# Two transformer blocks mixing several attention kinds, memory cross-attention and MLPs

A Trainium2 kernel in raw Bass, and a series of changes to it. Each change is traced through the code, then its result is given.

SP streams weight units into the four-slot `raw` ring. ScalarE rounds each unit into `w_hi`, VectorE puts the remainder in `w_lo`, and PE multiplies the high and low parts in three products per unit. PE writes each output block into one of two slots of `acc`, and VectorE takes it out and raises `block_taken`, which lets PE reuse the slot. Attention runs in `attend`, a step-skewed pipeline: scores go to `acc`, ScalarE takes exponentials, PE transposes through `pt` and forms outputs in `po`. RMS norms add squares on VectorE under `sums_ready`, fold four chunks into one with `fold_squares`, and let PE sum over partitions in `token_sums`, which raises `sums_done`. Every order between engines is a counted semaphore wait, with Python tallies keeping the counts on each side.

## The inputs

The reference program's inputs, by name, type and shape:

~~~text
x: float32 [1, 256, 2048]
mem: float32 [1, 256, 2048]
positions: int32 [1, 256]
g_mix: float32 [1, 2048]
w_in: float32 [1, 2048, 3904]
g_q_lat: float32 [1, 512]
w_uq: float32 [1, 512, 1536]
g_kv_lat: float32 [1, 256]
w_ukv: float32 [1, 256, 2048]
lambda_q1: float32 [1, 128]
lambda_k1: float32 [1, 128]
lambda_q2: float32 [1, 128]
lambda_k2: float32 [1, 128]
g_diff_sub: float32 [1, 256]
w_out: float32 [1, 2048, 2048]
g_xattn: float32 [1, 2048]
g_mem: float32 [1, 2048]
w_xq: float32 [1, 2048, 512]
w_xk: float32 [1, 2048, 512]
w_xv: float32 [1, 2048, 512]
w_xo: float32 [1, 512, 2048]
g_ffn: float32 [1, 2048]
w_gate: float32 [1, 2048, 5632]
w_up: float32 [1, 2048, 5632]
w_down: float32 [1, 5632, 2048]
g_final: float32 [2048]
p_2: float32 [1, 1, 256, 256]
g_mix_2: float32 [1, 2048]
w_in_2: float32 [1, 2048, 7168]
q_norm_2: float32 [1, 128]
k_norm_2: float32 [1, 128]
g_ret_2: float32 [1, 1024]
w_o_2: float32 [1, 2048, 2048]
g_ffn_2: float32 [1, 2048]
w_gate_2: float32 [1, 2048, 5632]
w_up_2: float32 [1, 2048, 5632]
w_down_2: float32 [1, 5632, 2048]
g_ple_2: float32 [1, 2048]
w_ple_gate_2: float32 [1, 2048, 2048]
b_ple_gate_2: float32 [1, 2048]
w_ple_proj_2: float32 [1, 256, 2048]
~~~

## The kernel

This version passes the check below. Parts that the changes do not touch are left out, as marked.

~~~python
from contextlib import ExitStack, contextmanager
import numpy as np
import concourse.bass as bass
from concourse import mybir
F32 = mybir.dt.float32
F32R = mybir.dt.float32r
I32 = mybir.dt.int32
ALU = mybir.AluOpType
ACT = mybir.ActivationFunctionType
AX = mybir.AxisListType
P = 128
T = 256
TT = T // P
D = 2048
KC = D // P
CB = 4
NB = CB * P
UK = 2
UE = UK * NB
RING = 4
MLA_H, NOPE, ROPE, Q_LAT, KV_LAT = 8, 128, 64, 512, 256
DIFF_H = 4
X_H = 4
A_H = R_H = 8
HID = 5632
PLE = 256
GROUPS = (4, 4, 3)
assert sum(GROUPS) * NB == HID and max(GROUPS) * CB <= KC
LAMBDA_INIT = 0.8 - 0.6 * 1.0
EPS = 1e-6
EPS_DIFF = 1e-5
NEG = -1e30
BCOLS = CB * T
VECTORS = (("g_mix", KC), ("g_q_lat", Q_LAT // P), ("g_kv_lat", KV_LAT // P), ("g_xattn", KC), ("g_mem", KC),
# ... lines 35 to 37 left out
VCOL = {}
for _name, _n in VECTORS:
    VCOL[_name] = sum(n for m, n in VECTORS[:len(VCOL)])
VN = sum(n for _, n in VECTORS)
VCOL["g_both"] = VN
THETA = 10000.0
ROUNDER = 1.5 * 2.0 ** 23
TWO_PI_1 = 6.28125
TWO_PI_2 = round((2 * np.pi - TWO_PI_1) * 2 ** 20) / 2 ** 20
TWO_PI_PARTS = (TWO_PI_1, TWO_PI_2, float(2 * np.pi - TWO_PI_1 - TWO_PI_2))
PI_IN = 3.1415925
C_IDENT, C_MASK, C_FREQ, C_N = 0, P, 2 * P, 2 * P + 4
U_IN = (Q_LAT + 512 + 3 * 1024) // NB * (KC // UK)
U_UQ = 3 * (Q_LAT // P // UK)
U_UKV = 4 * (KV_LAT // P // UK)
U_X = KC // UK
U_RES = D // NB * (KC // UK)
U_XO = D // NB * (CB // UK)
U_MLP = 2 * sum(GROUPS) * (KC // UK) + sum(D // NB * g * CB // UK for g in GROUPS)
U_IN2 = 14 * (KC // UK)
U_PLE = D // NB * (PLE // P // UK)
UNITS = U_IN + U_UQ + U_UKV + 2 * U_X + U_RES + U_X + U_XO + U_MLP + U_IN2 + U_RES + U_MLP + U_PLE + U_RES
AT_MEM = U_IN + U_UQ + U_UKV + RING
AT_DECAY = AT_MEM - RING + 2 * U_X + U_RES + U_X + U_XO + U_MLP + U_IN2 + RING
AT_P = AT_DECAY
N_MEM, N_DECAY, N_P = D * T // P // UE, R_H // 2, 1
RAWS = UNITS + N_MEM + N_DECAY + N_P
# ... lines 65 to 67 left out
    def add(self, n=1):
        self.fixed += n
        return self.value()
    def value(self, back=0):
        if self.turn is None:
            return self.fixed - back
        return self.turn * self.per + (self.fixed - back)
@contextmanager
def turns(engine, n, counts):
    start = {tally: tally.fixed for tally in counts}
    with engine.Fori(0, n) as turn:
        for tally, per in counts.items():
            tally.turn, tally.per = turn, per
        yield turn
    for tally, per in counts.items():
        assert tally.fixed - start[tally] == per, (tally.fixed - start[tally], per)
        tally.fixed += (n - 1) * per
        tally.turn = None
FIRST_JOBS = [("diff", h) for h in range(DIFF_H)] + [("mla", h) for h in range(MLA_H)]
CROSS_JOBS = [("cross", h) for h in range(X_H)]
SECOND_JOBS = [("ret", h) for h in range(R_H)] + [("moba", h) for h in range(A_H)]
JOBS = FIRST_JOBS + CROSS_JOBS + SECOND_JOBS
SCALE = {"mla": (NOPE + ROPE) ** -0.5, "diff": P ** -0.5, "cross": P ** -0.5, "moba": P ** -0.5}
def slot_of(n):
    return (n + (n < len(FIRST_JOBS))) % 2
def nth(n, kinds):
    return sum(kind in kinds for kind, _ in JOBS[:n + 1])
SOFT = ("diff", "mla", "cross", "moba")
KEPT = ("diff", "ret")
SPLIT = ("mla", "cross", "moba")
def outputs_at(n0, n_jobs, step):
    return [n for n in range(n0, n0 + n_jobs) if n - n0 + (1 if JOBS[n][0] == "ret" else 3) == step]
def two_blocks(nc: bass.Bass, stream, x_in, vectors, consts, tables, positions, out):
    with ExitStack() as ctx:
        def sb(name, shape, dt=F32):
            return ctx.enter_context(nc.sbuf_tensor(name, shape, dt))
        def sem(name):
            return ctx.enter_context(nc.semaphore(name))
# ... lines 106 to 129 left out
        acc = ctx.enter_context(nc.psum_tensor("acc", [P, 2, BCOLS], F32))
        pt = ctx.enter_context(nc.psum_tensor("pt", [P, 2, 2 * T], F32))
        po = ctx.enter_context(nc.psum_tensor("po", [P, 2, 2 * T], F32))
# ... lines 133 to 170 left out
        def chunks(t, first, n=CB):
            return t[:, first * T:(first + n) * T]
        def block_of(t, b):
            return t[:, bass.ds(b * BCOLS, BCOLS)]
# ... lines 175 to 178 left out
        def gain(name, c):
            return vec[:, bass.ds(c + VCOL[name], 1)]
# ... lines 181 to 186 left out
        DQ, DK, DV, QN, QR, KN, MV, KR = 0, 8, 16, 24, 32, 36, 44, 52
        XK, XV, XQ = 0, 4, 8
        AQ, AK, AV, RQ, RK, RV, RG = 0, 8, 16, 24, 32, 40, 48
        PP = 0
        NU = KC // UK
        NBD = D // NB
        ROTATED_FIRST, ROTATED_SECOND = 6, 8 + 2
        block = ctx.enter_context(nc.Block())
        @block.sync
        def _(sp):
# ... lines 197 to 207 left out
            with sp.Fori(0, RAWS // RING - 1) as i:
                for s in range(RING):
                    sp.wait_ge(raw_read, i * RING + (s + 1))
                    load(i * RING + (RING + s), s)
            for r in range(RAWS // RING * RING, RAWS):
                sp.wait_ge(raw_read, r - RING + 1)
                load(r, r % RING)
            for b in range(NBD):
                sp.wait_ge(out_ready, b + 1)
                sp.dma_start(block_of(out, b), block_of(x, b)).then_inc(out_stored, 16)
            sp.wait_ge(out_stored, 16 * NBD)
        @block.gpsimd
        def _(pool):
# ... lines 221 to 225 left out
        @block.tensor
        def _(pe):
            units, blocks, operands, seen, tiles, means, rotated, spreads = (Tally() for _ in range(8))
            job = [0]
            norm, mix = (norm_hi, norm_lo), (mix_hi, mix_lo)
            def unit_split():
                u = units.fixed - 1
                extra = (u >= AT_MEM) * N_MEM + (u >= AT_DECAY) * N_DECAY + (u >= AT_P) * N_P
                return units.value() + extra
            def one_block(n_units, act, k0=0, token_major=False, need=None, mid=None, mid_at=5):
                mids = mid if isinstance(mid, dict) else {mid_at: mid} if mid else {}
                act_hi, act_lo = act
                blocks.add()
                slot = (blocks.fixed - 1) % 2
                if blocks.fixed > 2:
                    pe.wait_ge(block_taken, blocks.value(2))
                for ki in range(n_units):
                    units.add()
                    s = (units.fixed - 1) % RING
                    pe.wait_ge(raw_read, unit_split())
                    if need:
                        pe.wait_ge(*need(ki))
                    for c in range(TT if token_major else CB):
                        for kk in range(UK):
                            k = k0 + ki * UK + kk
                            clear = ki == 0 and kk == 0 and (token_major or c % 2 == 0)
                            if token_major:
                                order = ((w_hi, act_hi), (w_lo, act_hi), (w_hi, act_lo))
                            else:
                                order = ((w_hi, act_hi), (w_hi, act_lo), (w_lo, act_hi))
                            for i, (w, a) in enumerate(order):
                                if token_major:
                                    last = pe.matmul(acc[:, slot, c * NB:(c + 1) * NB],
                                                     a[:, k * T + c * P:k * T + (c + 1) * P],
                                                     w[:, s, kk * NB:(kk + 1) * NB], start=clear and i == 0,
                                                     stop=ki == n_units - 1, skip_group_check=True)
                                else:
                                    last = pe.matmul(acc[:, slot, c * T:(c + 1) * T],
                                                     w[:, s, kk * NB + c * P:kk * NB + (c + 1) * P],
                                                     a[:, k * T:(k + 1) * T], start=clear and i == 0,
                                                     stop=ki == n_units - 1, skip_group_check=True)
                    last.then_inc(w_used, 1)
                    if ki in mids:
                        mids[ki]()
# ... lines 270 to 276 left out
            def means_read():
                if means.fixed:
                    pe.wait_ge(ms_ready, means.fixed)
            def token_sums(src, n, ready=None, bank=0, both=False):
                if bank == 0:
                    means_read()
                released(job[0] - 1)
                released(job[0] - 2)
                if ready:
                    pe.wait_ge(*ready)
                for c in range(n):
                    last = pe.matmul(po[:, bank, 0:T], ones[:, :], src[:, c * T:(c + 1) * T],
                              start=c == 0, stop=c == n - 1, skip_group_check=True)
                for t in range(TT if both else 0):
                    for c in range(n):
                        last = pe.matmul(po[:, bank, T + t:T + t + 1], src[:, c * T + t * P:c * T + (t + 1) * P],
                                         ones[:, 0:1], start=False, stop=c == n - 1, skip_group_check=True)
                last.then_inc(sums_done, 1)
                means.add()
            def added_sums(both=False, src=tmp_c):
                return lambda: token_sums(src, 1, (sums_ready, seen.add(NBD + 1)), both=both)
            def tile_sums(n, both=False):
                return lambda: token_sums(tmp_c, n, (tile_squares, tiles.add()), both=both)
            def transposed_read():
                means_read()
                if job[0]:
                    pe.wait_ge(probsT_ready, nth(transposed[0], SOFT))
            def head_sums(src, per=1):
                pe.wait_ge(tile_squares, tiles.add())
                transposed_read()
                for h in range(4):
                    for t in range(TT):
                        for c in range(per):
                            at = (h * per + c) * T + t * P
                            last = pe.matmul(pt[:, 0, h * TT + t:h * TT + t + 1], src[:, at:at + P], ones[:, 0:1],
                                             start=h == 0 and t == 0 and c == 0, stop=c == per - 1,
                                             skip_group_check=True)
                last.then_inc(sums_done, 1)
                means.add()
            def spread():
                pe.wait_ge(inverse_ready, spreads.add())
                transposed_read()
# ... lines 319 to 327 left out
            def operand_need(base):
                return lambda ki: (operand_ready, base + ki * UK // CB + 1)
            def residual(n_units, act, need=None, mid=None, peel=False):
                if mid or peel:
                    one_block(n_units, act, need=need, mid=mid)
                    one_block(n_units, act)
                with turns(pe, NBD // 2 - bool(mid or peel), {units: 2 * n_units, blocks: 2}):
                    for _ in range(2):
                        one_block(n_units, act, need=None if mid or peel else need)
            def mlp(need):
                for g, n in enumerate(GROUPS):
                    if g == 0:
                        one_block(NU, norm, need=need, mid=added_sums())
                        one_block(NU, norm)
                    with turns(pe, n - (g == 0), {units: 2 * NU, blocks: 2}):
                        one_block(NU, norm)
                        one_block(NU, norm)
                    down = operand_need(operands.fixed)
                    operands.add(n)
                    nd = n * CB // UK
                    with turns(pe, NBD // 2, {units: 2 * nd, blocks: 2}):
                        for _ in range(2):
                            one_block(nd, mix, need=down)
            def scores(n):
                kind, h = JOBS[n]
                slot = slot_of(n)
                if n >= 2:
                    if JOBS[n - 2][0] == "ret":
                        pe.wait_ge(decayed_ready, nth(n - 2, ("ret",)))
                    else:
                        pe.wait_ge(exp_ready, nth(n - 2, SOFT))
                if kind == "ret":
                    for kk in range(TT):
# ... lines 361 to 414 left out
            def first_scores():
                assert slot_of(job[0]) == blocks.fixed % 2
                pe.wait_ge(block_taken, blocks.fixed - 1)
                pe.wait_ge(heads_ready, rotated.fixed)
                scores(job[0])
            def attend(n_jobs, at=None, after=None, started=False):
                n0 = job[0]
                pe.wait_ge(block_taken, blocks.fixed)
                for i in range(n_jobs + 3):
                    if started <= i < n_jobs:
                        scores(n0 + i)
                    if at and i in at:
                        at[i]()
                    if 2 <= i < n_jobs + 2:
                        transposes(n0 + i - 2)
                    for n in outputs_at(n0, n_jobs, i):
                        values(n)
                    if after and i in after:
                        after[i]()
# ... lines 434 to 441 left out
            operands.add(NBD + 2)
            for _ in range(2):
                one_block(Q_LAT // P // UK, mix, need=lambda ki: (operand_ready, NBD + 2))
            for i in range(4):
                one_block(1, mix, k0=CB, token_major=i >= 2)
            one_block(Q_LAT // P // UK, mix)
            rotated.add(ROTATED_FIRST)
            one_block(NU, norm, token_major=True)
            one_block(NU, norm, token_major=True, mid=first_scores, mid_at=3)
            attend(len(FIRST_JOBS), {7: lambda: head_sums(chunks(heads, DK, 8), 2), 9: spread}, started=True)
            one_block(NU, norm, need=lambda ki: (raw_read, AT_MEM + ki * UK // CB + 1),
                      mid=added_sums(True, chunks(heads, DV)))
            one_block(NU, norm, token_major=True)
            operands.add(1)
            pe.wait_ge(operand_ready, operands.fixed)
            pe.wait_ge(head_split, MLA_H)
            residual(NU, mix)
            one_block(NU, norm, need=operand_need(operands.fixed), mid=added_sums())
            operands.add(NBD)
            attend(len(CROSS_JOBS))
            residual(CB // UK, mix, need=lambda ki: (head_split, MLA_H + UK * (ki + 1)))
# ... lines 463 to 477 left out
            one_block(NU, norm)
            one_block(NU, norm)
            one_block(NU, norm, token_major=True)
            one_block(NU, norm, token_major=True, mid=first_scores)
            def embedding():
                pe.wait_ge(exp_ready, nth(len(JOBS), SOFT))
                one_block(1, norm, need=lambda ki: (raw_read, AT_P + N_MEM + N_DECAY + N_P))
            last_step = len(SECOND_JOBS) + 2
            attend(len(SECOND_JOBS), {5: lambda: head_sums(chunks(heads, RK)), 7: spread,
                                      9: lambda: head_sums(chunks(heads, RK + 4)), 11: spread},
                   {last_step - 2: embedding, last_step - 1: embedding, last_step: embedding}, started=True)
            embedding()
            operands.add(2)
            pe.wait_ge(operand_ready, operands.fixed)
            pe.wait_ge(head_split, nth(len(JOBS), SPLIT))
            residual(NU, mix, peel=True)
            need = operand_need(operands.fixed)
            operands.add(NBD)
            mlp(need)
            residual(NU, norm, need=operand_need(operands.fixed), mid=added_sums())
            assert units.fixed == UNITS
        @block.scalar
        def _(act):
            raws, units, taken, rows, means, nmaxs = (Tally() for _ in range(6))
            job = [0]
            def take_raw():
                raws.add()
                at = raws.fixed - 1
                turn = at // RING + 1
                if raws.turn is not None:
                    turn = raws.turn * (raws.per // RING) + turn
                act.wait_ge(raw_landed[at % RING], turn * 16)
                return raw[:, at % RING, :]
            def split(n):
                for _ in range(n):
                    if units.turn is None and units.fixed == UNITS:
                        return
                    src = take_raw()
                    units.add()
                    if units.fixed > RING:
                        act.wait_ge(w_used, units.value(RING))
                    act.activation(w_hi[:, (units.fixed - 1) % RING, :], src, ACT.Copy).then_inc(w_hi_ready, 1)
            def roots(r):
                act.wait_ge(ms_ready, means.add())
                act.activation(r, r, ACT.Sqrt).then_inc(root_ready, 1)
            def split_with_root(r):
                split(NU - 2)
                roots(r)
                split(2)
            def wait_taken(n=1):
                act.wait_ge(block_taken, taken.add(n))
            def wait_rows():
                act.wait_ge(rows_ready, rows.add())
            def hi_gained(src, dst, b, name, n=CB):
                for c in range(n):
                    last = act.activation(dst[:, bass.ds(b * BCOLS + c * T, T)], src[:, c * T:(c + 1) * T], ACT.Copy,
                                          scale=gain(name, b * CB + c))
                last.then_inc(hi_ready, 1)
            def squares(src, dst=tmp_a[:, :]):
                act.activation(dst, src, ACT.Square).then_inc(squares_ready, 1)
            def swap(half):
                for a in range(0, P, 2 * half):
                    act.activation(tmp_b[a:a + half, :], tmp_a[a + half:a + 2 * half, :], ACT.Copy)
                    last = act.activation(tmp_b[a + half:a + 2 * half, :], tmp_a[a:a + half, :], ACT.Copy)
                last.then_inc(swap_ready, 1)
            def residual_block(b, name):
                wait_taken()
                squares(block_of(x, b))
                hi_gained(block_of(x, b), norm_hi, b, name)
            def residual(n_units, name, peel=0):
                for b in range(peel):
                    split(n_units)
                    residual_block(b, name)
                with turns(act, (NBD - peel) // 2, {units: 2 * n_units, raws: 2 * n_units, taken: 2}) as i:
                    for j in range(2):
                        split(n_units)
                        residual_block(i * 2 + (j + peel), name)
            def mlp(last_gain):
                def pair(i, first=False):
                    if first:
                        split_with_root(r_main[:, 0:T])
                    else:
                        split(NU)
                    wait_taken()
                    act.activation(tmp_b[:, :], tmp_a[:, :], ACT.Sigmoid).then_inc(func_ready, 1)
                    split(NU)
                    taken.add()
                    wait_rows()
                    act.activation(block_of(mix_hi, i), tmp_b[:, :], ACT.Copy).then_inc(hi_ready, 1)
                for g, n in enumerate(GROUPS):
                    nd = n * CB // UK
# ... lines 569 to 579 left out
                    else:
                        for b in range(NBD):
# ... lines 582 to 584 left out
                            for c in range(CB):
                                last = act.activation(chunks(tmp_d, c, 1), chunks(x, b * CB + c, 1), ACT.Square,
                                                      scale=gain("g_final", b * CB + c))
                            last.then_inc(squares_ready, 1)
                            hi_gained(block_of(x, b), norm_hi, b, "g_both")
            def exps(n):
                kind, h = JOBS[n]
                if kind == "ret":
                    return
                if n >= 3 and JOBS[n - 3][0] in SOFT:
                    act.wait_ge(trans_done, nth(n - 3, SOFT))
                act.wait_ge(nmax_ready, nth(n, SOFT))
                prob = probs[n % 3]
                for i in range(2 * TT if kind == "diff" else TT):
                    width = (i + 1) * P if kind == "moba" else T
                    last = act.activation(prob[:, i * T:i * T + width], acc[:, slot_of(n), i * T:i * T + width], ACT.Exp,
                                          bias=nmax[:, n % 3, i:i + 1], scale=SCALE[kind],
                                          accum_out=rowsum[:, n % 3, i:i + 1])
                last.then_inc(exp_ready, 1)
            def copy_transposed(n):
                kind, h = JOBS[n]
# ... lines 606 to 626 left out
            def attend(n_jobs, at=None, started=False):
                n0 = job[0]
                for i in range(n_jobs + 3):
                    if 2 <= i < n_jobs + 2:
                        copy_transposed(n0 + i - 2)
                    if started <= i < n_jobs:
                        exps(n0 + i)
                    for n in outputs_at(n0, n_jobs, i):
                        keep(n)
                    if at and i in at:
                        at[i]()
                job[0] += n_jobs
            def head_squares(src, dst, kept):
                act.wait_ge(kept_ready, kept)
                act.activation(dst, src, ACT.Square).then_inc(tile_squares, 1)
            def wait_scaled():
                act.wait_ge(ms_ready, means.add())
            def head_hi(first, src, wait=wait_scaled):
                wait()
                act.activation(chunks(mix_hi, first, src.shape[1] // T), src, ACT.Copy).then_inc(kept_hi_ready, 1)
# ... lines 647 to 650 left out
            def start_squares(b):
                if b:
                    act.wait_ge(sums_ready, b)
                squares(block_of(x, b))
            for b in range(2):
# ... lines 656 to 667 left out
            wait_taken()
            act.activation(tmp_c[:, :], tmp_a[:, :], ACT.Square).then_inc(tile_squares, 1)
            hi_gained(tmp_a, mix_hi, 0, "g_q_lat")
            split(4)
# ... lines 672 to 676 left out
            wait_taken()
            act.activation(tmp_c[:, 0:2 * T], tmp_a[:, 0:2 * T], ACT.Square).then_inc(tile_squares, 1)
            for c in range(KV_LAT // P):
                last = act.activation(chunks(mix_hi, CB + c, 1), chunks(tmp_a, c, 1), ACT.Copy,
                                      scale=gain("g_kv_lat", c))
            last.then_inc(hi_ready, 1)
            split_with_root(r_kv[:, :])
            wait_taken()
# ... lines 685 to 691 left out
            split(2)
            wait_taken()
            swap(ROPE // 2)
            split(NU)
            taken.add(2)
            split(4)
            exps(0)
            split(4)
            def memory(m):
                src = take_raw()
                if m == 0:
                    wait_rows()
                else:
                    act.wait_ge(sums_ready, NBD + 1 + m)
                squares(src, chunks(heads, DV + CB))
                hi_gained(src, norm_hi, m, "g_mem")
            attend(len(FIRST_JOBS), {
                6: lambda: head_squares(chunks(heads, DQ, 8), chunks(heads, DK, 8), DIFF_H),
                7: lambda: roots(r_head[:, :]),
                10: lambda: head_hi(8, chunks(heads, DQ, 8)),
                11: lambda: memory(0), 12: lambda: memory(1), 13: lambda: memory(2), 14: lambda: memory(3)},
                   started=True)
            split_with_root(r_aux[:, :])
            taken.add(2)
            split(NU)
            residual(NU, "g_xattn")
            split_with_root(r_main[:, 0:T])
            taken.add()
            attend(len(CROSS_JOBS))
            residual(CB // UK, "g_ffn")
# ... lines 722 to 729 left out
            for b in range(4):
                wait_taken()
                act.activation(tmp_b[:, :], tmp_a[:, :], ACT.Square).then_inc(tile_squares, 1)
                split(2)
                roots(r_head[:, :])
# ... lines 735 to 744 left out
            for b in range(2):
                split(NU)
                wait_taken()
                act.activation(tmp_b[:, :], tmp_a[:, :], ACT.Sigmoid).then_inc(func_ready, 1)
            split(2 * NU)
            taken.add(2 + NBD)
            def embedding():
                src = take_raw()
                act.activation(norm_hi[:, 0:2 * T], src[:, 0:2 * T], ACT.Copy).then_inc(hi_ready, 1)
            raws.add(N_DECAY)
            ret_kept = DIFF_H + 4
# ... lines 756 to 778 left out
        def _(dve):
# ... lines 780 to 782 left out
            def link(ins):
                ins.then_inc(dve_done, 1)
                dve.wait_ge(dve_done, own.add())
            def next_raw():
                raws.add()
                return raw[:, (raws.fixed - 1) % RING, :]
            def split(n):
                for _ in range(n):
                    if units.turn is None and units.fixed == UNITS:
                        return
                    src = next_raw()
                    dve.wait_ge(w_hi_ready, units.add())
                    s = (units.fixed - 1) % RING
                    dve.tensor_tensor(w_lo[:, s, :], src, w_hi[:, s, :].bitcast(F32), ALU.subtract)\
                        .then_inc(raw_read, 1)
# ... lines 798 to 804 left out
            def take_scaled(n_units, dst, r):
                src = block_end(n_units)
                took(dve.tensor_tensor(by_chunk(dst), by_chunk(src), over_chunks(r[:, 0:T]), ALU.mult))
            def take_token_major(n_units, first, width, b, r):
                src = block_end(n_units)
                for t in range(TT):
                    at = first * T + t * width + b * NB
                    last = dve.tensor_scalar(heads[:, at:at + NB], src[:, t * NB:(t + 1) * NB],
                                             r[:, T + t:T + t + 1], None, ALU.mult)
                took(last)
            def take_added(n_units, b):
                src = block_end(n_units)
                took(dve.tensor_tensor(block_of(x, b), block_of(x, b), src, ALU.add))
# ... lines 818 to 824 left out
            def head_mean_squares(count, eps):
                mean_squares(r_head[:, :], pt[:, 0, 0:4 * TT], count, eps)
            def head_inverses(factor=None):
                dve.wait_ge(root_ready, roots_n.add())
                ins = dve.reciprocal(r_head[:, :], r_head[:, :])
                if factor is not None:
                    link(ins)
                    ins = dve.tensor_scalar(r_head[:, :], r_head[:, :], factor, None, ALU.mult)
                ins.then_inc(inverse_ready, 1)
            def scaled(ins):
                ins.then_inc(ms_ready, 1)
                dve.wait_ge(ms_ready, means.add())
            def token_norm(r, count, both=False):
                w = T + TT if both else T
                mean_squares(r[:, 0:w], po[:, 0, 0:w], count, EPS)
                root_ready_of(r[:, 0:w])
            def split_with_norm(r, count, both=False, late=0):
                split(NU - 2)
                token_norm(r, count, both)
                split(2 - late)
            def add_squares(src=tmp_a, dst=tmp_c):
                dve.wait_ge(squares_ready, squared.add())
                if added.fixed:
                    dve.wait_ge(sums_ready, added.value())
                dve.tensor_tensor(dst[:, :], dst[:, :], src[:, :], ALU.add).then_inc(sums_ready, 1)
                added.add()
            def fold_squares(sums):
                dve.wait_ge(sums_ready, added.value())
                link(dve.tensor_tensor(chunks(sums, 0, 2), chunks(sums, 0, 2), chunks(sums, 2, 2), ALU.add))
                dve.tensor_tensor(chunks(sums, 0, 1), chunks(sums, 0, 1), chunks(sums, 1, 1), ALU.add)\
                    .then_inc(sums_ready, 1)
                added.add()
            def low(dst, src, hi, done=operand_ready):
                dve.wait_ge(hi_ready, his.add())
                dve.tensor_tensor(dst, src, hi.bitcast(F32), ALU.subtract).then_inc(done, 1)
            def low_gained(src, dst, b, name, n=CB, first=0, done=operand_ready):
                dve.wait_ge(hi_ready, his.add())
                dst_hi, dst_lo = dst
                for c in range(n):
                    at = bass.ds(b * BCOLS + (first + c) * T, T)
                    last = dve.scalar_tensor_tensor(out=dst_lo[:, at], in0=src[:, c * T:(c + 1) * T],
                                                    scalar=gain(name, b * CB + c), in1=dst_hi[:, at].bitcast(F32),
                                                    op0=ALU.mult, op1=ALU.subtract)
                last.then_inc(done, 1)
            def rotate(dst, cos, sin):
                dve.tensor_tensor(by_chunk(dst), by_chunk(tmp_a[:, :]), over_chunks(cos), ALU.mult)
                dve.wait_ge(swap_ready, swaps.add())
                link(dve.tensor_tensor(by_chunk(tmp_b[:, :]), by_chunk(tmp_b[:, :]), over_chunks(sin), ALU.mult))
                dve.tensor_tensor(dst, dst, tmp_b[:, :], ALU.add).then_inc(heads_ready, 1)
            def clear_sums(*which):
                for t in which:
                    link(dve.memset(t[:, :], 0.0))
            def residual_block(n_units, b, name):
                split(n_units - 1)
                take_added(n_units, b)
                split(1)
                add_squares()
                low_gained(block_of(x, b), (norm_hi, norm_lo), b, name)
            def residual(n_units, name):
                clear_sums(tmp_c)
                with turns(dve, NBD // 2, {units: 2 * n_units, raws: 2 * n_units, ends: 2 * n_units, taken: 2,
                                           squared: 2, added: 2, his: 2}) as i:
                    for j in range(2):
                        residual_block(n_units, i * 2 + j, name)
                fold_squares(tmp_c)
            def mlp(last_gain):
                def pair(i, first=False):
                    if first:
                        split_with_norm(r_main, D)
                    else:
                        split(NU)
                    take_scaled(NU, tmp_a[:, :], r_main)
                    split(NU)
                    dve.wait_ge(func_ready, funcs.add())
                    link(dve.tensor_tensor(tmp_a[:, :], tmp_a[:, :], tmp_b[:, :], ALU.mult))
                    take_scaled(NU, tmp_b[:, :], r_main)
                    dve.tensor_tensor(tmp_b[:, :], tmp_b[:, :], tmp_a[:, :], ALU.mult).then_inc(rows_ready, 1)
                    dve.wait_ge(rows_ready, rows.add())
                    low(block_of(mix_lo, i), tmp_b[:, :], block_of(mix_hi, i))
                for g, n in enumerate(GROUPS):
# ... lines 905 to 914 left out
                                split(nd)
                                take_added(nd, i * 2 + j)
                    elif last_gain:
                        residual(nd, last_gain)
                    else:
                        clear_sums(tmp_c, tmp_b)
                        with turns(dve, NBD // 2, {units: 2 * nd, raws: 2 * nd, ends: 2 * nd, taken: 2, squared: 4,
                                                   added: 4, his: 2}) as i:
                            for j in range(2):
                                b = i * 2 + j
                                split(nd - 1)
                                take_added(nd, b)
                                split(1)
                                add_squares()
                                add_squares(tmp_d, tmp_b)
                                low_gained(block_of(x, b), (norm_hi, norm_lo), b, "g_both")
                        fold_squares(tmp_c)
                        fold_squares(tmp_b)
            def maxima(n):
                kind, h = JOBS[n]
                dve.wait_ge(scores_done, n + 1)
                s = acc[:, slot_of(n), :]
                if kind == "ret":
                    if h % 2 == 0:
                        src = next_raw()
                        at = raws.fixed - 1
                        dve.wait_ge(raw_landed[at % RING], 16 * (at // RING + 1))
# ... lines 942 to 967 left out
            def normalise(n):
                kind, h = JOBS[n]
                if kind == "ret":
                    return
                dve.wait_ge(exp_ready, nth(n, SOFT))
                prob = probs[n % 3]
                w = 2 * TT if kind == "diff" else TT
# ... lines 975 to 991 left out
            def split_head(n):
                kind, h = JOBS[n]
                if kind in SPLIT:
                    low(chunks(mix_lo, h, 1), po[:, n % 2, 0:T], chunks(mix_hi, h, 1), head_split)
            def attend(n_jobs, at=None, started=False):
                n0 = job[0]
                for i in range(n_jobs + 4):
                    if started <= i < n_jobs:
                        maxima(n0 + i)
                    if 1 + started <= i <= n_jobs:
                        normalise(n0 + i - 1)
                    for n in outputs_at(n0, n_jobs, i - 1):
                        split_head(n)
                    if at and i in at:
                        at[i]()
                job[0] += n_jobs
            def diff_scale():
                dve.wait_ge(sums_done, sums.add())
                for e in range(2):
                    o = chunks(heads, DQ, 8).rearrange("p (h e t) -> p e h t", h=DIFF_H, e=2)[:, e]
                    last = dve.scalar_tensor_tensor(out=o, in0=o, scalar=gain("g_diff_sub", e), in1=by_chunk(both_pt),
                                                    op0=ALU.mult, op1=ALU.mult)
                scaled(last)
            def ret_scale(half):
# ... lines 1016 to 1021 left out
                scaled(last)
                dve.tensor_tensor(o, o, g, ALU.mult).then_inc(rows_ready, 1)
                dve.wait_ge(rows_ready, rows.add())
            def kept_low(first, src):
                n = src.shape[1] // T
                dve.wait_ge(kept_hi_ready, kept_his.add())
                dve.tensor_tensor(chunks(mix_lo, first, n), src, chunks(mix_hi, first, n).bitcast(F32), ALU.subtract)\
                    .then_inc(operand_ready, 1)
# ... lines 1030 to 1036 left out
            dve.tensor_tensor(vec[:, VCOL["g_both"]:VCOL["g_both"] + KC], vec[:, VCOL["g_final"]:VCOL["g_final"] + KC],
                              vec[:, VCOL["g_mix_2"]:VCOL["g_mix_2"] + KC], ALU.mult)
            for b in range(2):
                low_gained(block_of(x, b), (norm_hi, norm_lo), b, "g_mix")
                split(2)
            for b in range(NBD):
                if b < 2:
                    low_gained(block_of(x, b + 2), (norm_hi, norm_lo), b + 2, "g_mix")
                add_squares()
                if b == NBD - 1:
                    fold_squares(tmp_c)
                split(1)
            dve.wait_ge(sums_done, sums.add())
            dve.tensor_copy(lam[:, 2:4], po[:, 1, 0:2]).then_inc(rows_ready, 1)
            dve.wait_ge(rows_ready, rows.add())
            dve.wait_ge(con_landed, 32)
            pos, angle, turn_n = heads[:, 0:T], heads[:, BCOLS:2 * BCOLS], heads[:, 2 * BCOLS:3 * BCOLS]
            link(dve.tensor_copy(pos, tmp_b[:, 0:T].bitcast(I32)))
            for i in range(4):
                last = dve.tensor_scalar(chunks(angle, i, 1), pos, con[:, C_FREQ + i // 2:C_FREQ + i // 2 + 1], None,
# ... lines 1057 to 1079 left out
            link(last)
            dve.tensor_scalar(tab[:, :], angle, PI_IN, -PI_IN, ALU.min, ALU.max).then_inc(rows_ready, 1)
            rows.add()
            split(2)
# ... lines 1084 to 1096 left out
            last.then_inc(heads_ready, 1)
            split_with_norm(r_kv, KV_LAT, True)
            take_scaled(NU, tmp_a[:, :], r_main)
            rotate(chunks(heads, DQ), cos_w, sin_w)
            for b in range(1, 4):
                split(NU)
                take_scaled(NU, tmp_a[:, :], r_main)
                rotate(chunks(heads, DQ + b * CB), cos_w, sin_w)
            for b in range(2):
                split(1)
                take_scaled(2, chunks(heads, QN + b * CB), r_aux)
                split(1)
            for b in range(2):
                split(1)
                take_scaled(1, chunks(heads, KN + b * CB), r_kv)
            for b in range(2):
                split(1)
                take_token_major(1, MV, 8 * P, b, r_kv)
            split(2)
            take_scaled(2, tmp_a[:, :], r_aux)
            rotate(chunks(heads, QR), cos_n, sin_n)
            split(NU)
            take_token_major(NU, DV, 8 * P, 0, r_main)
            split(4)
            maxima(0)
            split(2)
            normalise(0)
            split(1)
            take_token_major(NU, DV, 8 * P, 1, r_main)
            split(1)
            mem_sums, mem_squares = chunks(heads, DV), chunks(heads, DV + CB)
            def clear_memory_sums():
                dve.memset(mem_sums, 0.0).then_inc(rows_ready, 1)
                dve.wait_ge(rows_ready, rows.add())
            def memory(m):
                src = next_raw()
                add_squares(mem_squares, mem_sums)
                low_gained(src, (norm_hi, norm_lo), m, "g_mem", done=raw_read)
                if m == N_MEM - 1:
                    fold_squares(mem_sums)
            attend(len(FIRST_JOBS), {
                7: lambda: head_mean_squares(2 * P, EPS_DIFF),
                8: lambda: head_inverses(1.0 - LAMBDA_INIT),
                9: diff_scale,
                11: lambda: (kept_low(8, chunks(heads, DQ, 8)), clear_memory_sums()),
                12: lambda: memory(0), 13: lambda: memory(1), 14: lambda: memory(2), 15: lambda: memory(3)}, started=True)
            split_with_norm(r_aux, D, True)
            take_scaled(NU, chunks(heads, XK), r_aux)
            split(NU)
            take_token_major(NU, XV, 4 * P, 0, r_aux)
            residual(NU, "g_xattn")
            split_with_norm(r_main, D, late=1)
            take_scaled(NU, chunks(heads, XQ), r_main)
            split(1)
            attend(len(CROSS_JOBS))
# ... lines 1152 to 1159 left out
            link(dve.tensor_tensor(r_main[:, :], r_main[:, :], r_kv[:, :], ALU.mult))
            dve.tensor_scalar(r_main[:, :], r_main[:, :], EPS, None, ALU.add).then_inc(rows_ready, 1)
            dve.wait_ge(rows_ready, rows.add())
            split(2)
            root_ready_of(r_main[:, :])
# ... lines 1165 to 1211 left out
            def embedding(b):
                split(1)
                took(dve.tensor_copy(block_of(heads, PP // CB + b), block_end(1)))
# ... lines 1215 to 1287 left out
def vectors_of(a):
    return np.concatenate([np.asarray(a[name]).reshape(n, P).T for name, n in VECTORS], axis=1)
# ... lines 1290 to 1309 left out
def kernel(**inputs):
# ... lines 1311 to 1319 left out
    for name, value in arrays.items():
        arrays[name] = value = np.ascontiguousarray(value)
        aps.append(nc.dram_tensor(name, value.shape, mybir.dt.from_np(value.dtype), kind="ExternalInput").ap())
    out = nc.dram_tensor("out", (P, KC * T), F32, kind="ExternalOutput").ap()
# ... lines 1324 to 1327 left out
~~~

## The check

Each version is built for the chip and then run in the instruction-level simulator with its race detector on. The run must end, and the outputs must be finite and agree with the reference within bounds. A version can fail by a data race (a PSUM bank conflict among them), a semaphore race, a deadlock, NaN or inf, wrong values, a read of memory that it has not written, or a refusal by the build. The simulator fills memory that was never written with NaN and refuses most reads of bytes that still belong to an earlier tile.

## Change 1, to the kernel above

~~~diff
--- before.py
+++ after.py
@@ -232,14 +232,16 @@
                 u = units.fixed - 1
                 extra = (u >= AT_MEM) * N_MEM + (u >= AT_DECAY) * N_DECAY + (u >= AT_P) * N_P
                 return units.value() + extra
-            def one_block(n_units, act, k0=0, token_major=False, need=None, mid=None, mid_at=5):
+            def one_block(n_units, act, k0=0, token_major=False, need=None, mid=None, mid_at=5, part=None):
+                part = part or range(n_units)
                 mids = mid if isinstance(mid, dict) else {mid_at: mid} if mid else {}
                 act_hi, act_lo = act
-                blocks.add()
+                if part[0] == 0:
+                    blocks.add()
                 slot = (blocks.fixed - 1) % 2
-                if blocks.fixed > 2:
+                if part[0] == 0 and blocks.fixed > 2:
                     pe.wait_ge(block_taken, blocks.value(2))
-                for ki in range(n_units):
+                for ki in part:
                     units.add()
                     s = (units.fixed - 1) % RING
                     pe.wait_ge(raw_read, unit_split())
@@ -293,8 +295,8 @@
                                          ones[:, 0:1], start=False, stop=c == n - 1, skip_group_check=True)
                 last.then_inc(sums_done, 1)
                 means.add()
-            def added_sums(both=False, src=tmp_c):
-                return lambda: token_sums(src, 1, (sums_ready, seen.add(NBD + 1)), both=both)
+            def added_sums(both=False, src=tmp_c, n=NBD):
+                return lambda: token_sums(src, 1, (sums_ready, seen.add(n + 1)), both=both)
             def tile_sums(n, both=False):
                 return lambda: token_sums(tmp_c, n, (tile_squares, tiles.add()), both=both)
             def transposed_read():
@@ -448,9 +450,15 @@
             rotated.add(ROTATED_FIRST)
             one_block(NU, norm, token_major=True)
             one_block(NU, norm, token_major=True, mid=first_scores, mid_at=3)
-            attend(len(FIRST_JOBS), {7: lambda: head_sums(chunks(heads, DK, 8), 2), 9: spread}, started=True)
-            one_block(NU, norm, need=lambda ki: (raw_read, AT_MEM + ki * UK // CB + 1),
-                      mid=added_sums(True, chunks(heads, DV)))
+            def memory_keys(part, mid=None):
+                if part[0] == 0:
+                    pe.wait_ge(exp_ready, len(FIRST_JOBS))
+                one_block(NU, norm, need=lambda ki: (raw_read, AT_MEM + ki * UK // CB + 1), mid=mid, part=part)
+            last_step = len(FIRST_JOBS) + 2
+            attend(len(FIRST_JOBS), {7: lambda: head_sums(chunks(heads, DK, 8), 2), 9: spread},
+                   {last_step - 2: lambda: memory_keys(range(0, 1)), last_step - 1: lambda: memory_keys(range(1, 2))},
+                   started=True)
+            memory_keys(range(2, NU), added_sums(True, chunks(heads, DV), 2 * N_MEM - 1))
             one_block(NU, norm, token_major=True)
             operands.add(1)
             pe.wait_ge(operand_ready, operands.fixed)
@@ -533,8 +541,8 @@
                     last = act.activation(dst[:, bass.ds(b * BCOLS + c * T, T)], src[:, c * T:(c + 1) * T], ACT.Copy,
                                           scale=gain(name, b * CB + c))
                 last.then_inc(hi_ready, 1)
-            def squares(src, dst=tmp_a[:, :]):
-                act.activation(dst, src, ACT.Square).then_inc(squares_ready, 1)
+            def squares(src):
+                act.activation(tmp_a[:, :], src, ACT.Square).then_inc(squares_ready, 1)
             def swap(half):
                 for a in range(0, P, 2 * half):
                     act.activation(tmp_b[a:a + half, :], tmp_a[a + half:a + 2 * half, :], ACT.Copy)
@@ -698,18 +706,12 @@
             exps(0)
             split(4)
             def memory(m):
-                src = take_raw()
-                if m == 0:
-                    wait_rows()
-                else:
-                    act.wait_ge(sums_ready, NBD + 1 + m)
-                squares(src, chunks(heads, DV + CB))
-                hi_gained(src, norm_hi, m, "g_mem")
+                hi_gained(take_raw(), norm_hi, m, "g_mem")
             attend(len(FIRST_JOBS), {
                 6: lambda: head_squares(chunks(heads, DQ, 8), chunks(heads, DK, 8), DIFF_H),
                 7: lambda: roots(r_head[:, :]),
                 10: lambda: head_hi(8, chunks(heads, DQ, 8)),
-                11: lambda: memory(0), 12: lambda: memory(1), 13: lambda: memory(2), 14: lambda: memory(3)},
+                9: lambda: memory(0), 11: lambda: memory(1), 12: lambda: memory(2), 13: lambda: memory(3)},
                    started=True)
             split_with_root(r_aux[:, :])
             taken.add(2)
@@ -1125,12 +1127,17 @@
             take_token_major(NU, DV, 8 * P, 1, r_main)
             split(1)
             mem_sums, mem_squares = chunks(heads, DV), chunks(heads, DV + CB)
-            def clear_memory_sums():
-                dve.memset(mem_sums, 0.0).then_inc(rows_ready, 1)
-                dve.wait_ge(rows_ready, rows.add())
             def memory(m):
                 src = next_raw()
-                add_squares(mem_squares, mem_sums)
+                dve.wait_ge(hi_ready, his.fixed + 1)
+                if m:
+                    dve.wait_ge(sums_ready, added.value())
+                dve.tensor_tensor(mem_squares if m else mem_sums, src, src, ALU.mult).then_inc(sums_ready, 1)
+                added.add()
+                if m:
+                    dve.wait_ge(sums_ready, added.value())
+                    dve.tensor_tensor(mem_sums, mem_sums, mem_squares, ALU.add).then_inc(sums_ready, 1)
+                    added.add()
                 low_gained(src, (norm_hi, norm_lo), m, "g_mem", done=raw_read)
                 if m == N_MEM - 1:
                     fold_squares(mem_sums)
@@ -1138,8 +1145,8 @@
                 7: lambda: head_mean_squares(2 * P, EPS_DIFF),
                 8: lambda: head_inverses(1.0 - LAMBDA_INIT),
                 9: diff_scale,
-                11: lambda: (kept_low(8, chunks(heads, DQ, 8)), clear_memory_sums()),
-                12: lambda: memory(0), 13: lambda: memory(1), 14: lambda: memory(2), 15: lambda: memory(3)}, started=True)
+                10: lambda: memory(0), 12: lambda: memory(1), 13: lambda: memory(2),
+                14: lambda: memory(3), 15: lambda: kept_low(8, chunks(heads, DQ, 8))}, started=True)
             split_with_norm(r_aux, D, True)
             take_scaled(NU, chunks(heads, XK), r_aux)
             split(NU)
~~~

The change issues the first two units of the memory-key block inside the last attend steps, moves the memory squaring from ScalarE to VectorE, and reschedules `memory` and `kept_low`. Two things are to be checked: whether every score read of the `acc` slot has finished before `memory_keys` writes it, and whether the `sums_ready` count that `added_sums` awaits equals the increments VectorE makes through `fold_squares`.

There are 12 first jobs, and the hook after step 12 calls `memory_keys(range(0, 1))`; the last `scores` call, for job 11, is issued at step 11. Each `exps(n)` waits `nmax_ready` for job n's maximum, then raises `exp_ready` on its last read of `acc`. `memory_keys` waits for 12 before its first matmul, so the scores in both slots have been read. The assert in `first_scores` makes `blocks.fixed` odd, so the new block lands in slot 1. `blocks.add()` runs only when `part[0] == 0` and `clear` only at `ki == 0`, so later parts accumulate in that slot. Units 0 and 1 need `raw_read` at `AT_MEM + 1`, which `memory(0)` raises at VectorE step 10.

On VectorE `memory(0)` raises `sums_ready` once and `memory(1)` to `memory(3)` twice each, 7 in all; `fold_squares(mem_sums)` adds the eighth. PE passes `2 * N_MEM - 1`, so `seen.add(n + 1)` advances by 8. The eighth increment is the fold's last add, so `token_sums` reads a complete chunk 0.

Verdict: it passes the check.

Result: the version passed the check.

## Change 2, on top of change 1

~~~diff
--- before.py
+++ after.py
@@ -711,7 +711,7 @@
                 6: lambda: head_squares(chunks(heads, DQ, 8), chunks(heads, DK, 8), DIFF_H),
                 7: lambda: roots(r_head[:, :]),
                 10: lambda: head_hi(8, chunks(heads, DQ, 8)),
-                9: lambda: memory(0), 11: lambda: memory(1), 12: lambda: memory(2), 13: lambda: memory(3)},
+                8: lambda: memory(0), 9: lambda: memory(1), 11: lambda: memory(2), 12: lambda: memory(3)},
                    started=True)
             split_with_root(r_aux[:, :])
             taken.add(2)
@@ -877,9 +877,7 @@
                 for t in which:
                     link(dve.memset(t[:, :], 0.0))
             def residual_block(n_units, b, name):
-                split(n_units - 1)
                 take_added(n_units, b)
-                split(1)
                 add_squares()
                 low_gained(block_of(x, b), (norm_hi, norm_lo), b, name)
             def residual(n_units, name):
@@ -887,8 +885,8 @@
                 with turns(dve, NBD // 2, {units: 2 * n_units, raws: 2 * n_units, ends: 2 * n_units, taken: 2,
                                            squared: 2, added: 2, his: 2}) as i:
                     for j in range(2):
+                        split(n_units)
                         residual_block(n_units, i * 2 + j, name)
-                fold_squares(tmp_c)
             def mlp(last_gain):
                 def pair(i, first=False):
                     if first:
@@ -923,10 +921,9 @@
                         with turns(dve, NBD // 2, {units: 2 * nd, raws: 2 * nd, ends: 2 * nd, taken: 2, squared: 4,
                                                    added: 4, his: 2}) as i:
                             for j in range(2):
+                                split(nd)
                                 b = i * 2 + j
-                                split(nd - 1)
                                 take_added(nd, b)
-                                split(1)
                                 add_squares()
                                 add_squares(tmp_d, tmp_b)
                                 low_gained(block_of(x, b), (norm_hi, norm_lo), b, "g_both")
@@ -1144,9 +1141,9 @@
             attend(len(FIRST_JOBS), {
                 7: lambda: head_mean_squares(2 * P, EPS_DIFF),
                 8: lambda: head_inverses(1.0 - LAMBDA_INIT),
-                9: diff_scale,
-                10: lambda: memory(0), 12: lambda: memory(1), 13: lambda: memory(2),
-                14: lambda: memory(3), 15: lambda: kept_low(8, chunks(heads, DQ, 8))}, started=True)
+                9: lambda: (diff_scale(), memory(0)),
+                10: lambda: memory(1), 11: lambda: kept_low(8, chunks(heads, DQ, 8)),
+                12: lambda: memory(2), 13: lambda: memory(3)}, started=True)
             split_with_norm(r_aux, D, True)
             take_scaled(NU, chunks(heads, XK), r_aux)
             split(NU)
~~~

The change moves the `memory` and `kept_low` calls to earlier attend steps, places each residual block's whole `split` before `take_added`, and drops `fold_squares(tmp_c)` from `residual`. Two things are to be checked: whether PE has finished reading the `DV` chunks before `memory(0)` overwrites them, and whether `sums_ready` and chunk 0 of `tmp_c` reach what `added_sums` expects after each `residual`.

The last diff job is job 3, and `outputs_at` puts its `values` call at PE step 6. VectorE opens step 9 with `maxima(9)`, which waits `scores_done` for 10, and `scores(9)` is issued at PE step 9. The Trainium skill (TensorE: Matmul & The Clock Gate) states that matmuls complete in program order, so `DV` is free for `memory(0)`.

VectorE's opening norm gives 4 + 1 increments of `sums_ready` and the memory norm 8, so 13. `residual(NU, "g_xattn")` now adds only its four `add_squares`, reaching 17. PE's next `one_block` carries `mid=added_sums()`, which asks `NBD + 1` = 5 more, 18. PE stops there before its `last.then_inc(sums_done, 1)`. VectorE has entered `split_with_norm(r_main, D, late=1)`, whose `token_norm` needs that very sum, and its next `add_squares` lies beyond this norm. Each engine waits for the other.

Chunk 0 of `tmp_c` also lacks the other three chunks, a wrong value, but `token_sums` would read it only after the wait that never passes.

Verdict: it deadlocks.

Result: the version deadlocked.

~~~text
DeadlockException: Deadlock detected!
simulate(): machine quiescent with 12 timeline(s) still parked — deadlock:
  Core 0: DVE waits for PE, PE waits for DVE.
  The program has branches, so an instruction said to be still to come may never run.
  Core 0: DVE is stuck at I-17748 (TensorScalarPtr, kernel.py:825): sums_done (Sem120) is 7 and must be >= 8. PE I-2983 (Matmult, kernel.py:290) would add 1, but PE is stuck at it; 17 more instructions would add to it.
  Core 0: PE is stuck at I-2983 (Matmult, kernel.py:290): sums_ready (Sem119) is 17 and must be >= 18. DVE I-17841 (TensorTensor, kernel.py:851) would add 1, but comes 44 instructions after I-17748, where DVE is stuck; 11 more instructions would add to it.
[cut]
~~~

## Change 3, on top of change 1

~~~diff
--- before.py
+++ after.py
@@ -930,8 +930,6 @@
                                 add_squares()
                                 add_squares(tmp_d, tmp_b)
                                 low_gained(block_of(x, b), (norm_hi, norm_lo), b, "g_both")
-                        fold_squares(tmp_c)
-                        fold_squares(tmp_b)
             def maxima(n):
                 kind, h = JOBS[n]
                 dve.wait_ge(scores_done, n + 1)
@@ -1045,8 +1043,6 @@
                 if b < 2:
                     low_gained(block_of(x, b + 2), (norm_hi, norm_lo), b + 2, "g_mix")
                 add_squares()
-                if b == NBD - 1:
-                    fold_squares(tmp_c)
                 split(1)
             dve.wait_ge(sums_done, sums.add())
             dve.tensor_copy(lam[:, 2:4], po[:, 1, 0:2]).then_inc(rows_ready, 1)
@@ -1105,9 +1101,11 @@
                 take_scaled(NU, tmp_a[:, :], r_main)
                 rotate(chunks(heads, DQ + b * CB), cos_w, sin_w)
             for b in range(2):
-                split(1)
+                split(2)
                 take_scaled(2, chunks(heads, QN + b * CB), r_aux)
-                split(1)
+            split(2)
+            take_scaled(2, tmp_a[:, :], r_aux)
+            rotate(chunks(heads, QR), cos_n, sin_n)
             for b in range(2):
                 split(1)
                 take_scaled(1, chunks(heads, KN + b * CB), r_kv)
~~~

The change removes the `fold_squares` calls after the last `mlp` group and the opening norm, regroups the `QN` splits, and adds a `QR` take and `rotate` before the `KN` blocks. Two things are to be checked: whether VectorE takes blocks from `acc` in the order and number PE produces them, and whether `sums_ready` and `tmp_c` hold what PE's token sums require.

PE's printed order is two blocks of `Q_LAT // P // UK` = 2 units, four of 1 unit, one of 2 units, then two token-major blocks of `NU`: nine. VectorE now takes QN, QN, QR, KN, KN, MV, MV, QR, DV, DV, ten takes, because the old QR take after MV stays. Its third take would meet the first KN block. That is a fault, but the opening norm stands earlier in the program.

In that norm VectorE calls `add_squares()` for each `b in range(NBD)`, four increments of `sums_ready`. The removed `fold_squares(tmp_c)` gave the fifth and gathered four chunks into chunk 0, the only one `token_sums(src, 1, ...)` reads. `added_sums` therefore waits `seen.add(n + 1)` with `n=NBD`, which is 5. The count stays at 4, so PE never raises `sums_done` for this norm. VectorE needs that sum for `r_main` before `take_scaled(NU, tmp_a[:, :], r_main)`, and its next `sums_ready` increment is in `memory(0)`, at attend step 10, behind that take. The circle is closed. The folds removed from `mlp` lie later still.

Verdict: it deadlocks.

Result: the version deadlocked.

~~~text
DeadlockException: Deadlock detected!
simulate(): machine quiescent with 20 timeline(s) still parked — deadlock:
  Core 0: DVE waits for PE, PE waits for DVE.
  The program has branches, so an instruction said to be still to come may never run.
  Core 0: DVE is stuck at I-16984 (TensorScalarPtr, kernel.py:825): sums_done (Sem120) is 1 and must be >= 2. PE I-292 (Matmult, kernel.py:294) would add 1, but comes 2 instructions after I-290, where PE is stuck; 23 more instructions would add to it.
  Core 0: PE is stuck at I-290 (Matmult, kernel.py:290): sums_ready (Sem119) is 4 and must be >= 5. DVE I-17386 (TensorTensor, kernel.py:1133) would add 1, but comes 228 instructions after I-16984, where DVE is stuck; 23 more instructions would add to it.
[cut]
~~~

## Change 4, on top of change 1

~~~diff
--- before.py
+++ after.py
@@ -711,7 +711,7 @@
                 6: lambda: head_squares(chunks(heads, DQ, 8), chunks(heads, DK, 8), DIFF_H),
                 7: lambda: roots(r_head[:, :]),
                 10: lambda: head_hi(8, chunks(heads, DQ, 8)),
-                9: lambda: memory(0), 11: lambda: memory(1), 12: lambda: memory(2), 13: lambda: memory(3)},
+                8: lambda: memory(0), 9: lambda: memory(1), 11: lambda: memory(2), 12: lambda: memory(3)},
                    started=True)
             split_with_root(r_aux[:, :])
             taken.add(2)
@@ -1144,9 +1144,9 @@
             attend(len(FIRST_JOBS), {
                 7: lambda: head_mean_squares(2 * P, EPS_DIFF),
                 8: lambda: head_inverses(1.0 - LAMBDA_INIT),
-                9: diff_scale,
-                10: lambda: memory(0), 12: lambda: memory(1), 13: lambda: memory(2),
-                14: lambda: memory(3), 15: lambda: kept_low(8, chunks(heads, DQ, 8))}, started=True)
+                9: lambda: (diff_scale(), memory(0)),
+                10: lambda: memory(1), 11: lambda: kept_low(8, chunks(heads, DQ, 8)),
+                12: lambda: memory(2), 13: lambda: memory(3)}, started=True)
             split_with_norm(r_aux, D, True)
             take_scaled(NU, chunks(heads, XK), r_aux)
             split(NU)
~~~

The change runs the `memory` calls one or two steps earlier on ScalarE and on VectorE, and moves `kept_low` from step 15 to step 11. Two things are to be checked: whether the `hi_ready`, `ms_ready` and `kept_hi_ready` waits can all be met in the new order, and whether PE has finished reading `DV` when `memory(0)` writes `mem_sums`.

`memory` runs on ScalarE at steps 8, 9, 11, 12 and on VectorE at 9, 10, 12, 13. `split_head` also draws on `hi_ready`, through `low`. ScalarE calls `keep(n)` at step n + 3 before `at[i]`, and VectorE calls `split_head(n)` at step n + 4 before `at[i]`, so with every pair one step apart both engines keep one order of counts. `roots` at ScalarE step 7 and `head_hi` at step 10 wait on `ms_ready`; `diff_scale` raises the latter count at VectorE step 9. `kept_low` at step 11 waits `kept_hi_ready`, raised by `head_hi` at step 10. `memory(0)` and `memory(1)` need ScalarE steps 8 and 9, ahead of `head_hi`. These waits form no circle.

The last diff job is job 3, with `values` at PE step 6. VectorE step 9 opens with `maxima(9)`, waiting `scores_done` for 10, and `scores(9)` is issued at PE step 9. By the Trainium skill's TensorE: Matmul & The Clock Gate, matmuls complete in program order, so the reads of `DV` have ended before `mem_sums` is written.

Verdict: it passes the check.

Result: the version passed the check.
